# A change to a kernel

A Trainium2 kernel in Tile. Each change is traced through the code before it is run; then its result is given, and at the end why.

## The inputs

From the reference program:

~~~python
D_MODEL = 1024
BATCH = 1
SEQ = 256
DEPTH = 4
HEAD_DIM = 64
N_HEADS = D_MODEL // HEAD_DIM
SWA_KV_HEADS = max(1, N_HEADS // 8)
N_MIXERS = 3
SB_BLOCK = 128
MOBA_BLOCK = 256
MOBA_TOPK = 3
MOBA_QCHUNK = 16
SWA_WINDOW = 128
ROPE_THETA = 10000.0
D_FF = -(-8 * D_MODEL // (3 * 256)) * 256
EPS = 1e-6
kernel_name = "hybrid_sb_moba_swa_adaln_trunk"
_drawn_inputs = setup_inputs
def setup_inputs(seed: int = 0) -> dict:
    key = jax.random.key(seed)
    ks = jax.random.split(key, 20)
    d = D_MODEL
    hd = N_HEADS * HEAD_DIM
    n_sb, n_moba, n_swa = (DEPTH + 2) // 3, (DEPTH + 1) // 3, DEPTH // 3
    def nrm(k, shape, scale):
        return jax.random.normal(k, shape, jnp.float32) * scale
    return {
        "x": nrm(ks[0], (BATCH, SEQ, d), 1.0),
        "c": nrm(ks[1], (BATCH, d), 1.0),
        "ada_w": nrm(ks[2], (DEPTH, d, 6 * d), 0.5 * d ** -0.5),
        "ada_b": nrm(ks[3], (DEPTH, 6 * d), 0.02),
        "norm_gain": 1.0 + nrm(ks[4], (DEPTH, 2, d), 0.02),
        "ffn_w_gate": nrm(ks[5], (DEPTH, d, D_FF), d ** -0.5),
        "ffn_w_up": nrm(ks[6], (DEPTH, d, D_FF), d ** -0.5),
        "ffn_w_down": nrm(ks[7], (DEPTH, D_FF, d), D_FF ** -0.5),
        "sb_w_in": nrm(ks[8], (n_sb, d, 3 * hd), d ** -0.5),
        "sb_w_out": nrm(ks[9], (n_sb, hd, d), hd ** -0.5),
        "moba_w_in": nrm(ks[10], (n_moba, d, 3 * hd), d ** -0.5),
        "moba_qk_gain": 1.0 + nrm(ks[11], (n_moba, 2, HEAD_DIM), 0.02),
        "moba_w_out": nrm(ks[12], (n_moba, hd, d), hd ** -0.5),
        "swa_w_in": nrm(ks[13], (n_swa, d, (N_HEADS + 2 * SWA_KV_HEADS) * HEAD_DIM), d ** -0.5),
        "swa_qk_gain": 1.0 + nrm(ks[14], (n_swa, 2, HEAD_DIM), 0.02),
        "swa_sinks": nrm(ks[15], (n_swa, N_HEADS), 0.5),
        "swa_w_out": nrm(ks[16], (n_swa, hd, d), hd ** -0.5),
    }
def setup_inputs(seed=0):
    import zlib
    import numpy as np
    out = dict(_drawn_inputs(seed))
    spreads = {}
    factors = {'norm_gain': 4.028, 'moba_qk_gain': 8.0, 'swa_qk_gain': 8.0, 'swa_sinks': 200.0}
    for name, (base, spread) in spreads.items():
        noise = np.random.default_rng([zlib.crc32(name.encode()), seed]).standard_normal(out[name].shape)
        drawn = base * np.exp(spread * noise) if base else spread * noise
        out[name] = __import__('jax').numpy.asarray(drawn.astype(out[name].dtype))
    for name, factor in factors.items():
        out[name] = (out[name] * factor).astype(out[name].dtype)
    return out
~~~

## The kernel

This version passes the check below. Lines that stand in the diff are not repeated here, as marked.

~~~python
from contextlib import ExitStack
import numpy as np
import concourse.bass as bass
import concourse.tile as tile
from concourse import mybir
from concourse._compat import with_exitstack
F32 = mybir.dt.float32
F32R = mybir.dt.float32r
BF16 = mybir.dt.bfloat16
AF = mybir.ActivationFunctionType
ALU = mybir.AluOpType
AX = mybir.AxisListType
PSUM = bass.MemoryType.PSUM
P = 128
D = 1024
S = 256
KT = D // P
DEPTH = 4
NH = 16
HD = 64
DFF = 2816
FT = DFF // P
EPS = 1e-6
CH = 2048
NEG = -1.0e30
QK_SCALE = HD ** -0.5
LOG_EXP = "natural_log_exp_and_others"
SILU = "silu_and_others"
MIX = [i % 3 for i in range(DEPTH)]
MOD_ORDER = (
    [(c, k) for k in range(KT) for c in (1, 0)]
    + [(2, k) for k in range(KT)]
# ... lines 33 to 42 stand in the diff
    rawp = sb("raw", 5)
    hip = sb("whi", 3)
    lop = sb("wlo", 3)
    xpool = sb("x", 1)
    hpool = sb("h", 1)
    apool = sb("act", 22)
    opool = sb("tmp", 2)
    small = sb("small", 2)
    pp = ctx.enter_context(tc.tile_pool(name="ps", bufs=1, space=PSUM))
    PBUFS = {"pj": 1, "wo": 2, "z": 2, "at": 2, "o": 1}
    def ptile(tag):
        return pp.tile([P, 512], F32, tag=tag, name=f"ps_{tag}", bufs=PBUFS[tag])
    def atile(dt, name):
        return apool.tile([P, 512], dt, tag="act", name=name)
    total_w = sum(n_chunks(MIX[l]) for l in range(depth))
# ... lines 58 to 88 stand in the diff
            t = rawp.tile([P, CH], F32, tag="raw", name="raw")
            src = wst[e[1]] if e[0] == "w" else ada[e[1] * N_ADA + e[2]]
            nc.sync.dma_start(t, src)
            raws[state["dma"]] = t
            state["dma"] += 1
    def mod_at(l, c, k):
        i = MOD_ORDER.index((c, k))
        if not (l == 0 and i < 2 * KT):
            i = MOD_ORDER.index((c, KT - 1))
        prep(a_event[(l, i // 2)])
        return mod_col(l, c, k)
    def mod_col(l, c, k):
        return mods[l][:, c * KT + k : c * KT + k + 1]
    def ada_chunk(l, i, raw):
        if l not in mods:
            mods[l] = small.tile([P, 48], F32, tag="mod", name="mod")
# ... lines 105 to 114 stand in the diff
        elif cks[1][1] == KT - 1:
            todo = [(c, 0, KT) for c in sorted({c for c, _ in cks})]
        else:
            todo = []
        for c, k, n in todo:
            sl = slice(c * KT + k, c * KT + k + n)
            bsl = slice(l * 48 + sl.start, l * 48 + sl.stop)
            nc.vector.tensor_add(m[:, sl], m[:, sl], adab_sb[:, bsl])
            if c in (1, 4):
                g0 = (l * 2 + (c == 4)) * KT + k
                nc.vector.scalar_tensor_tensor(
                    m[:, sl], m[:, sl], 1.0, gain_sb[:, g0 : g0 + n], ALU.add, ALU.mult
                )
    def prep(n):
        n = min(n, len(events) - 1)
        while state["prep"] <= n:
            i = state["prep"]
            issue(i)
            e, raw = events[i], raws.pop(i)
            if e[0] == "a":
                ada_chunk(e[1], e[2], raw)
            else:
                hi = hip.tile([P, CH], F32R, tag="hi", name="hi")
                lo = lop.tile([P, CH], F32R, tag="lo", name="lo")
# ... lines 139 to 184 stand in the diff
            follow(u, tables["load"])
        tables["users"] = []
    def uses_table(ins):
        if tables["load"] is not None:
            follow(tables["load"], ins)
        tables["users"].append(ins)
        return ins
    acc = {}
    def sumsq(k):
        sq = opool.tile([P, S], F32, tag="sq", name="sq")
        nc.scalar.activation(sq, xT[k], AF.Square)
        if k == 0:
            acc["t"] = sq
        elif k < KT - 1:
            a = opool.tile([P, S], F32, tag="sqa", name="sqa")
            nc.vector.tensor_add(a, acc["t"], sq)
            acc["t"] = a
        if k == KT - 2:
            acc["p"] = ptile("at")
            nc.tensor.matmul(acc["p"][:, :S], mean_w, acc["t"], start=True, stop=False)
        if k == KT - 1:
            nc.tensor.matmul(acc["p"][:, :S], mean_w, sq, start=False, stop=True)
    def norm(l, sub):
        c_scale, c_shift = (1, 0) if sub == 0 else (4, 3)
        rstd = opool.tile([P, S], F32, tag="rstd", name="rstd")
        if sub == 0:
            table_set(LOG_EXP)
        uses_table(nc.scalar.activation(rstd, acc["p"][:, :S], AF.Ln, bias=eps_t))
        uses_table(nc.scalar.activation(rstd, rstd, AF.Exp, scale=-0.5))
        if sub == 1:
            table_set(SILU)
        hh, hl = [], []
        for k in range(KT):
            t = opool.tile([P, S], F32, tag="ht", name="ht")
# ... lines 219 to 230 stand in the diff
        nc.tensor.matmul(ps, whi, alo, start=False, stop=False, skip_group_check=True)
        nc.tensor.matmul(ps, wlo, ahi, start=False, stop=stop, skip_group_check=True)
    def tt3(ps, hhi, hlo, whi, wlo, start, stop):
        nc.tensor.matmul(ps, hhi, whi, start=start, stop=False, skip_group_check=True)
        nc.tensor.matmul(ps, hhi, wlo, start=False, stop=False, skip_group_check=True)
        nc.tensor.matmul(ps, hlo, whi, start=False, stop=stop, skip_group_check=True)
# ... lines 237 to 244 stand in the diff
                k = 2 * c + kk
                for j in range(2):
                    tok = slice(j * P, (j + 1) * P)
                    for n in range(2):
# ... lines 249 to 263 stand in the diff
        v = [[None, None], [None, None]]
        for j in range(2):
            for n in range(2):
                v[j][n] = atile(F32, "v")
                nc.scalar.copy(v[j][n], ps[j][n])
        return v
# ... lines 270 to 276 stand in the diff
            a = a_tiles[hh_]
            pt = ptile("at")
            for b in range(3):
# ... lines 280 to 292 stand in the diff
            rows = slice(hh_ * HD, (hh_ + 1) * HD)
            at = ats[hh_]
            nc.tensor.matmul(po[rows, 0:S], vf(1, h), at[:, P : 3 * P], start=True, stop=False, skip_group_check=True)
            nc.tensor.matmul(po[rows, 0:P], vf(0, h), at[:, 0:P], start=False, stop=True, skip_group_check=True)
        if pair % 2 == 0:
            oT["hi", pair // 2] = atile(F32R, "oth")
            oT["lo", pair // 2] = atile(F32R, "otl")
        cols = slice((pair % 2) * S, (pair % 2 + 1) * S)
        hi, lo = oT["hi", pair // 2][:, cols], oT["lo", pair // 2][:, cols]
        nc.scalar.copy(hi, po[:, :S])
        nc.vector.tensor_sub(lo, po[:, :S], hi.bitcast(F32))
    def o_of(part, k):
        return oT[part, k // 2][:, (k % 2) * S : (k % 2 + 1) * S]
    def out_proj_part(wbase, banks, ks, chunks):
        for k in ks:
            for c in chunks:
                whi, wlo = need(wbase + c)
                for j in range(2):
                    cols = slice(k * S + j * P, k * S + (j + 1) * P)
                    reg = banks[c][:, j * S : (j + 1) * S]
                    mm3(reg, whi[:, cols], wlo[:, cols], o_of("hi", k), o_of("lo", k), k == 0 and j == 0, k == KT - 1)
    def out_proj(l, wbase, last_step):
        banks = {0: ptile("wo"), 1: ptile("wo")}
        out_proj_part(wbase, banks, range(KT - 1), (0, 1))
        last_step()
        out_proj_part(wbase, banks, (KT - 1,), (0, 1))
        for c in (0, 1):
            for j in range(2):
                residual(l, 2, 2 * c + j, banks[c][:, j * S : (j + 1) * S])
        for c in (2, 3):
            bank = ptile("wo")
            whi, wlo = need(wbase + c)
            for j in range(2):
                for k in range(KT):
# ... lines 327 to 361 stand in the diff
                nc.scalar.activation(e, e, AF.Exp, scale=-1.0)
# ... lines 363 to 383 stand in the diff
        nc.sync.dma_start(gt, qkg[which].unsqueeze(0).to_broadcast([P, 2, HD]))
        rc = opool.tile([P, 2, 2, HD], F32, tag="ropec", name="ropec", bufs=1)
        nc.sync.dma_start(rc, ropec)
        tab = opool.tile([P, 2, 2, 2, HD], F32, tag="ropet", name="ropet", bufs=1)
        hf = HD // 2
        for qk in range(2):
            g = gt[:, qk, :]
            for j in range(2):
                nc.vector.tensor_mul(tab[:, j, qk, 0, :], rc[:, j, 0, :], g)
                nc.vector.tensor_mul(tab[:, j, qk, 1, 0:hf], rc[:, j, 1, 0:hf], g[:, hf:HD])
                nc.vector.tensor_mul(tab[:, j, qk, 1, hf:HD], rc[:, j, 1, hf:HD], g[:, 0:hf])
        return tab
    def rope(src, n, tab, j, qk, rstd):
        hf = HD // 2
        s3 = src.rearrange("p (h d) -> p h d", d=HD)
        sq = opool.tile([P, 512], F32, tag="rsq", name="rsq")
        sq3 = sq[:, : n * HD].rearrange("p (h d) -> p h d", d=HD)
        nc.scalar.activation(sq[:, : n * HD], src, AF.Square)
        ss = small.tile([P, 8], F32, tag="ss", name="ss")
        nc.vector.tensor_reduce(ss[:, :n], sq3, AX.X, ALU.add)
        y = atile(F32, "roped")
        y3 = y[:, : n * HD].rearrange("p (h d) -> p h d", d=HD)
        cos = tab[:, j, qk, 0, :].unsqueeze(1).to_broadcast([P, n, HD])
        nc.vector.tensor_mul(y3, s3, cos)
        for f in range(2):
            a, b = slice(f * hf, (f + 1) * hf), slice((1 - f) * hf, (2 - f) * hf)
            sn = tab[:, j, qk, 1, a].unsqueeze(1).to_broadcast([P, n, hf])
            nc.vector.tensor_mul(sq3[:, :, a], s3[:, :, b], sn)
        nc.vector.tensor_add(y3, y3, sq3)
        t = small.tile([P, 8], F32, tag="rst", name="rst")
        nc.vector.tensor_scalar(ss[:, :n], ss[:, :n], 1.0 / HD, EPS, ALU.mult, ALU.add)
        nc.scalar.activation(t[:, :n], ss[:, :n], AF.Ln)
        nc.scalar.activation(t[:, :n], t[:, :n], AF.Exp, scale=-0.5)
        u = small.tile([P, 8], F32, tag="rsu", name="rsu")
        nc.vector.tensor_mul(u[:, :n], ss[:, :n], t[:, :n])
        nc.vector.scalar_tensor_tensor(u[:, :n], u[:, :n], -0.5, t[:, :n], ALU.mult, ALU.mult)
        nc.vector.scalar_tensor_tensor(rstd, u[:, :n], 1.5, t[:, :n], ALU.add, ALU.mult)
        return y
    def softmax(p, q, kk, rows_k, qscale, mask, sink):
        tiles = []
        for hd in range(2):
# ... lines 425 to 431 stand in the diff
            sc = qscale[:, :, h]
            nb = small.tile([P, 2], F32, tag="nb", name="nb")
            es = None
            if sink is None:
                nc.vector.scalar_tensor_tensor(nb, mx, -1.0, sc, ALU.mult, ALU.mult)
            else:
                nc.vector.tensor_mul(mx, mx, sc)
                nc.vector.tensor_scalar(nb, mx, sink[:, h : h + 1], -1.0, ALU.max, ALU.mult)
                es = small.tile([P, 2], F32, tag="es", name="es")
                nc.scalar.activation(es, nb, AF.Exp, bias=sink[:, h : h + 1])
            a = opool.tile([P, 384], F32, tag="a", name="a", bufs=4)
            sm = small.tile([P, 2], F32, tag="sm", name="sm")
            nc.scalar.activation(a[:, 0:S], z[:, 0:S], AF.Exp, scale=sc[:, 0:1], bias=nb[:, 0:1], accum_out=sm[:, 0:1])
            nc.scalar.activation(a[:, S : S + P], z[:, S : S + P], AF.Exp, scale=sc[:, 1:2], bias=nb[:, 1:2], accum_out=sm[:, 1:2])
            if es is not None:
                nc.vector.tensor_add(sm, sm, es)
            nc.vector.reciprocal(sm, sm)
            nc.vector.tensor_scalar_mul(a[:, 0:S], a[:, 0:S], sm[:, 0:1])
            nc.vector.tensor_scalar_mul(a[:, S : S + P], a[:, S : S + P], sm[:, 1:2])
            tiles.append(a)
        return tiles
    def transposed(srcs):
        pt = ptile("at")
        for i, s in enumerate(srcs):
            nc.tensor.transpose(pt[:, i * P : (i + 1) * P], s, ident)
# ... lines 457 to 516 stand in the diff
            nc.scalar.copy(vt[:, j * P : (j + 1) * P], pkv[j][:, P:S])
            r = small.tile([P, 8], F32, tag="rk", name="rk")
            y = rope(pkv[j][:, 0:P], 2, tab, j, 1, r[:, 0:2])
            y3 = y[:, 0:P].rearrange("p (h d) -> p h d", d=HD)
            d = atile(F32, "kdup")
            d4 = d[:, 0:S].rearrange("p (h c d) -> p h c d", h=2, d=HD)
            for c in range(2):
                nc.vector.tensor_mul(d4[:, :, c, :], y3, r[:, 0:2].unsqueeze(2).to_broadcast([P, 2, HD]))
# ... lines 525 to 541 stand in the diff
            finish(p - 1)
        out_proj(l, wbase + 5, lambda: finish(7))
    def ffn(l, wbase, hh, hl):
        ahi = [atile(F32R, "ahi") for _ in range(FT // 2)]
        alo = [atile(F32R, "alo") for _ in range(FT // 2)]
        tags = ["pj", "z", "z", "at"]
        def evac(f, ps):
            cols = slice((f % 2) * S, (f % 2 + 1) * S)
            hi, lo = ahi[f // 2][:, cols], alo[f // 2][:, cols]
            s = opool.tile([P, S], F32, tag="silu", name="silu")
            uses_table(nc.scalar.activation(s, ps[:, 0:S], AF.Silu))
            nc.vector.tensor_mul(s, s, ps[:, S : 2 * S])
            nc.scalar.copy(hi, s)
            nc.vector.tensor_sub(lo, s, hi.bitcast(F32))
        banks = [ptile(tags[0]), ptile(tags[1])]
        ws = [need(wbase), need(wbase + 1, 1)]
        for k in range(KT):
            for c in range(2):
                for j in range(2):
                    cols = slice(k * S + j * P, k * S + (j + 1) * P)
                    mm3(banks[c][:, j * S : (j + 1) * S], ws[c][0][:, cols], ws[c][1][:, cols], hh[k], hl[k], k == 0 and j == 0, k == KT - 1)
        for c in range(2):
            evac(c, banks[c])
        for f in range(2, FT):
            whi, wlo = need(wbase + f)
            ps = ptile(tags[f % 4])
            for j in range(2):
                for k in range(KT):
                    cols = slice(k * S + j * P, k * S + (j + 1) * P)
                    mm3(ps[:, j * S : (j + 1) * S], whi[:, cols], wlo[:, cols], hh[k], hl[k], k == 0, k == KT - 1)
            evac(f, ps)
        for dt in range(KT):
            ps = ptile("wo")
            for k in range(FT):
                i = dt * FT + k
                whi, wlo = need(wbase + FT + i // 16)
                cols = slice((i % 16) * P, (i % 16 + 1) * P)
                half = slice((k % 2) * S, (k % 2 + 1) * S)
                mm3(ps[:, :S], whi[:, cols], wlo[:, cols], ahi[k // 2][:, half], alo[k // 2][:, half], k == 0, k == FT - 1)
            if l + 1 < depth:
                residual(l, 5, dt, ps[:, :S])
            else:
                nc.vector.scalar_tensor_tensor(xT[dt], ps[:, :S], mod_at(l, 5, dt), xT[dt], ALU.mult, ALU.add)
                nc.sync.dma_start(out[dt], xT[dt])
    for k in range(KT):
        sumsq(k)
    prep(3)
    wbase = 0
    for l in range(depth):
        hh, hl = norm(l, 0)
        (sb_layer, moba_layer, swa_layer)[MIX[l]](l, wbase, hh, hl)
        wbase += layer_w[l] - FT - FT // 2
        hh, hl = norm(l, 1)
        ffn(l, wbase, hh, hl)
        wbase += FT + FT // 2
def _k_major(w, ks):
    n = w.shape[1]
    t = w.reshape(-1, ks, P, n).transpose(0, 2, 1, 3)
    return t.reshape(t.shape[0], P, ks * n)
def _weights(inp, depth=DEPTH):
# ... lines 602 to 626 stand in the diff
        for f in range(FT):
            gu = np.concatenate([inp[n][l][:, f * P : (f + 1) * P] for n in ("ffn_w_gate", "ffn_w_up")], 1)
            out += list(_k_major(gu, KT))
        dn = inp["ffn_w_down"][l].reshape(FT, P, KT, P).transpose(2, 0, 1, 3).reshape(FT // 2, 16, P, P)
        out += list(dn.transpose(0, 2, 1, 3).reshape(FT // 2, P, CH))
    return np.ascontiguousarray(np.stack(out))
def _arrays(inp, depth=DEPTH):
    arr = {}
    arr["wst"] = _weights(inp, depth)
    aw = []
    for l in range(depth):
        tiles = inp["ada_w"][l].T.reshape(6, KT, P, D)
# ... lines 639 to 648 stand in the diff
    inv = f32(1.0) / (f32(10000.0) ** (np.arange(0, HD, 2, dtype=f32) / f32(HD)))
    ang = (np.arange(S, dtype=f32)[::-1, None] * inv[None, :]).astype(f32)
    cos, sin = np.cos(ang).astype(f32), np.sin(ang).astype(f32)
    tab = np.stack([np.concatenate([cos, cos], 1), np.concatenate([-sin, sin], 1)], 1)
# ... lines 653 to 667 stand in the diff
    arrays = _arrays({k: np.asarray(v) for k, v in inputs.items()})
    nc = bacc.Bacc("TRN2", target_bir_lowering=False, num_devices=1)
    args = [
        nc.dram_tensor(n, arrays[n].shape, mybir.dt.from_np(arrays[n].dtype), kind="ExternalInput").ap() for n in _NAMES
    ]
    args.append(nc.dram_tensor("out", (KT, P, S), F32, kind="ExternalOutput").ap())
    with tile.TileContext(nc) as tc:
        trunk(tc, *args)
    r = run_bass_kernel_spmd(nc, [arrays], core_ids=[0])
    got = r.results[0]["out"]
    return np.ascontiguousarray(got.reshape(D, S).T[::-1])[None]
~~~

## The check

Each version is built for the chip and then run in the instruction-level simulator with its race detector on. The run must end, and the outputs must be finite and agree with the reference within bounds. A version can fail by a data race, a semaphore race, a deadlock, NaN or inf, wrong values, a read of memory that it has not written, or a refusal by the build. The simulator fills memory that was never written with NaN and refuses most reads of bytes that still belong to an earlier tile. Tile gives a tile its slot at its first write; tiles of one tag take their slots in the order in which the code first writes them, while other ready work may be reordered; a deadlock over slots is found when the kernel is built.

## Change 1, to the kernel above

~~~diff
--- before.py
+++ after.py
@@ -33,10 +33,12 @@
     + [(c, k) for k in range(KT) for c in (4, 3)]
     + [(5, k) for k in range(KT)]
 )
+MIXER_ADA = {3: 20}
+FFN_ADA = [16, 16, 8, 0]
 def n_chunks(kind):
     return {0: 4 + 8 + 4, 1: 4 + 8 + 4, 2: 4 + 1 + 4}[kind] + FT + FT // 2
 @with_exitstack
-def trunk(ctx: ExitStack, tc, wst, ada, xin, cin, adab, gain, qkg, sinks, ropec, consts, scanreset, maskb, out, depth=DEPTH):
+def trunk(ctx: ExitStack, tc, wst, ada, xin, cin, small0, small1, masks, qkg, sinks, ropec, out, depth=DEPTH):
     nc = tc.nc
     sb = lambda name, bufs: ctx.enter_context(tc.tile_pool(name=name, bufs=bufs))
     cpool = sb("const", 1)
@@ -58,31 +60,40 @@
     layer_w = [n_chunks(MIX[l]) for l in range(depth)]
     N_ADA = len(MOD_ORDER) // 2
     events = []
+    queue = [("a", l, i) for l in range(depth) for i in range(N_ADA)]
     w = 0
     for l in range(depth):
-        queue = [("a", 0, i) for i in range(N_ADA)] if l == 0 else []
-        queue += [("a", l + 1, i) for i in range(N_ADA)] if l + 1 < depth else []
         n_att = layer_w[l] - FT - FT // 2
-        for i in range(layer_w[l]):
-            if l == 0 and i < 4:
-                take, before = 2, True
-            elif i < n_att:
-                take, before = (1 if l == 0 or i % 3 == 2 else 0), False
-            else:
-                take, before = -(-len(queue) // (layer_w[l] - i)), False
-            ads, queue = queue[:take], queue[take:]
-            events += ads + [("w", w)] if before else [("w", w)] + ads
-            w += 1
-        assert not queue
+        if l == 0:
+            for i in range(KT):
+                events += [queue.pop(0), ("w", w)]
+                w += 1
+        done = KT if l == 0 else 0
+        for slots, last in ((n_att - done, (l, MIXER_ADA.get(l, 20))), (FT + FT // 2, (l + 1, FFN_ADA[l]))):
+            n_ada = sum(e[1:] < last for e in queue)
+            for i in range(slots):
+                events.append(("w", w))
+                w += 1
+                at = lambda i: min(n_ada, max(i * n_ada // slots, min(4, i) if slots > FT else 0))
+                for _ in range(at(i + 1) - at(i)):
+                    events.append(queue.pop(0))
+    assert not queue
     w_event = {e[1]: n for n, e in enumerate(events) if e[0] == "w"}
     a_event = {(e[1], e[2]): n for n, e in enumerate(events) if e[0] == "a"}
     raws = {}
     split = {}
     mods = {}
-    state = {"dma": 0, "prep": 0}
+    state = {"dma": 0, "prep": 0, "after": {}}
     cact = cpool.tile([P, D], F32, name="cact")
-    adab_sb = cpool.tile([P, DEPTH * 48], F32, name="adab")
-    gain_sb = cpool.tile([P, DEPTH * 2 * KT], F32, name="gain")
+    def follow(a, b):
+        tc.add_manual_dep(
+            b.ins, a.ins.name,
+            mybir.DependencyInfo(mybir.DependencyClass.NoSync, mybir.DependencyReason.DATA),
+            reason="table set order",
+        )
+    def filler(engine, ins):
+        if engine in state["after"]:
+            follow(state["after"][engine], ins)
     def issue(n):
         while state["dma"] <= min(n, len(events) - 1):
             e = events[state["dma"]]
@@ -105,10 +116,10 @@
         m = mods[l]
         for j in range(2):
             c, k = MOD_ORDER[2 * i + j]
-            nc.vector.scalar_tensor_tensor(
+            filler("v", nc.vector.scalar_tensor_tensor(
                 raw[:, j * D : (j + 1) * D], raw[:, j * D : (j + 1) * D], 1.0, cact,
                 ALU.mult, ALU.mult, accum_out=mod_col(l, c, k),
-            )
+            ))
         cks = [MOD_ORDER[2 * i], MOD_ORDER[2 * i + 1]]
         if l == 0 and i < KT:
             todo = [(c, k, 1) for c, k in cks]
@@ -139,46 +150,39 @@
                 H = CH // 2
                 for j in range(2):
                     cols = slice(j * H, (j + 1) * H)
-                    nc.scalar.copy(hi[:, cols], raw[:, cols])
-                    nc.vector.tensor_sub(lo[:, cols], raw[:, cols], hi[:, cols].bitcast(F32))
+                    filler("s", nc.scalar.copy(hi[:, cols], raw[:, cols]))
+                    filler("v", nc.vector.tensor_sub(lo[:, cols], raw[:, cols], hi[:, cols].bitcast(F32)))
                 split[e[1]] = (hi, lo)
             state["prep"] += 1
             issue(i + 4)
     def need(wi, ahead=2):
         prep(w_event[min(wi + ahead, total_w - 1)])
         return split[wi]
-    issue(0)
     craw = rawp.tile([P, CH], F32, tag="raw", name="raw")
     nc.sync.dma_start(craw[:, :D], cin.to_broadcast([P, D]))
-    xT = []
-    for k in range(KT):
-        t = xpool.tile([P, S], F32, name=f"x{k}")
-        nc.sync.dma_start(t, xin[k])
-        xT.append(t)
-    nc.sync.dma_start(adab_sb, adab)
-    nc.sync.dma_start(gain_sb, gain)
-    con = cpool.tile([P, 3 * P], F32, name="con")
-    nc.sync.dma_start(con, consts)
-    ident, mean_w, strict_T = (con[:, i * P : (i + 1) * P] for i in range(3))
-    scan_reset_sb = cpool.tile([P, 384], F32, name="scanreset")
-    nc.sync.dma_start(scan_reset_sb, scanreset)
-    nc.sync.dma_start(craw[:, D : D + S], maskb)
+    early = cpool.tile([P, P + DEPTH * 64], F32, name="early")
+    nc.sync.dma_start(early, small0)
+    mean_w = early[:, 0:P]
+    adab_sb = early[:, P : P + DEPTH * 48]
+    gain_sb = early[:, P + DEPTH * 48 :]
+    xall = xpool.tile([P, KT * S], F32, name="x")
+    nc.sync.dma_start(xall, xin)
+    xT = [xall[:, k * S : (k + 1) * S] for k in range(KT)]
+    issue(2)
+    late = cpool.tile([P, P + 384], F32, name="late")
+    nc.sync.dma_start(late, small1)
+    ident, scan_reset = late[:, 0:P], late[:, P:]
+    nc.sync.dma_start(craw[:, D : D + 3 * P], masks)
     identb = cpool.tile([P, P], BF16, name="identb")
     nc.vector.tensor_copy(identb, ident)
-    window_b = cpool.tile([P, S], BF16, name="windowb")
-    nc.vector.tensor_copy(window_b, craw[:, D : D + S])
-    causal_b = window_b[:, 0:P]
+    mask_b = cpool.tile([P, 3 * P], BF16, name="maskb")
+    nc.vector.tensor_copy(mask_b, craw[:, D : D + 3 * P])
+    causal_b, window_b, strict_b = mask_b[:, 0:P], mask_b[:, 0 : 2 * P], mask_b[:, 2 * P :]
     eps_t = cpool.tile([P, 1], F32, name="eps")
     nc.vector.memset(eps_t, EPS)
     sink_sb = cpool.tile([P, NH], F32, name="sinks")
     nc.sync.dma_start(sink_sb, sinks.to_broadcast([P, NH]))
     tables = {"users": [nc.scalar.activation(cact, craw[:, :D], AF.Silu)], "load": None}
-    def follow(a, b):
-        tc.add_manual_dep(
-            b.ins, a.ins.name,
-            mybir.DependencyInfo(mybir.DependencyClass.NoSync, mybir.DependencyReason.DATA),
-            reason="table set order",
-        )
     def table_set(name):
         tables["load"] = nc.scalar.preload_act_table_set(name)
         for u in tables["users"]:
@@ -219,12 +223,14 @@
             nc.vector.scalar_tensor_tensor(t, xT[k], mod_at(l, c_scale, k), rstd, ALU.mult, ALU.mult)
             hi = hpool.tile([P, S], F32R, tag=f"hh{k}", name="hh")
             lo = hpool.tile([P, S], F32R, tag=f"hl{k}", name="hl")
-            nc.scalar.activation(hi, t, AF.Identity, bias=mod_at(l, c_shift, k))
-            nc.vector.scalar_tensor_tensor(
+            ins_hi = nc.scalar.activation(hi, t, AF.Identity, bias=mod_at(l, c_shift, k))
+            ins_lo = nc.vector.scalar_tensor_tensor(
                 lo, t, mod_at(l, c_shift, k), hi.bitcast(F32), ALU.add, ALU.subtract
             )
             hh.append(hi)
             hl.append(lo)
+            last = {"s": ins_hi, "v": ins_lo}
+        state["after"] = last
         return hh, hl
     def mm3(ps, whi, wlo, ahi, alo, start, stop):
         nc.tensor.matmul(ps, whi, ahi, start=start, stop=False, skip_group_check=True)
@@ -237,8 +243,8 @@
     def residual(l, c_gate, dt, ps):
         nc.vector.scalar_tensor_tensor(xT[dt], ps, mod_at(l, c_gate, dt), xT[dt], ALU.mult, ALU.add)
         sumsq(dt)
-    def wide_proj(wbase, hh, hl):
-        ps = [[ptile("pj"), ptile("wo")], [ptile("wo"), ptile("z")]]
+    def wide_proj(wbase, hh, hl, tags):
+        ps = [[ptile(tags[0]), ptile(tags[1])], [ptile(tags[2]), ptile(tags[3])]]
         for c in range(4):
             whi, wlo = need(wbase + c)
             for kk in range(2):
@@ -249,15 +255,15 @@
                         cols = slice(kk * D + n * 512, kk * D + (n + 1) * 512)
                         tt3(ps[j][n], hh[k][:, tok], hl[k][:, tok], whi[:, cols], wlo[:, cols], k == 0, k == KT - 1)
         return ps
-    def half_proj(wbase, hh, hl):
-        ps = [ptile("wo"), ptile("wo")]
+    def half_proj(wbase, hh, hl, tags):
+        ps = [ptile(tags[0]), ptile(tags[1])]
         for c in range(2):
             whi, wlo = need(wbase + c)
-            for kk in range(4):
-                k = 4 * c + kk
-                cols = slice(kk * 512, (kk + 1) * 512)
-                for j in range(2):
-                    tok = slice(j * P, (j + 1) * P)
+            for j in range(2):
+                tok = slice(j * P, (j + 1) * P)
+                for kk in range(4):
+                    k = 4 * c + kk
+                    cols = slice(kk * 512, (kk + 1) * 512)
                     tt3(ps[j], hh[k][:, tok], hl[k][:, tok], whi[:, cols], wlo[:, cols], k == 0, k == KT - 1)
         return ps
     def evac_v(ps):
@@ -270,7 +276,7 @@
     def v_of(v, j, h):
         return v[j][h // 8][:, (h % 8) * HD : (h % 8 + 1) * HD]
     oT = {}
-    def apply_v(pair, a_tiles, vf, masked):
+    def apply_v(pair, a_tiles, vf):
         po = ptile("o")
         ats = []
         for hh_ in range(2):
@@ -280,13 +286,10 @@
                 blk = slice(b * P, (b + 1) * P)
                 nc.tensor.transpose(pt[:, blk], a[:, blk], ident)
             at = opool.tile([P, 384], F32, tag="aT", name="aT", bufs=3)
-            if masked:
-                src = pt[:, 0:384].rearrange("p (b t) -> p b t", t=P)[:, 0::2, :]
-                dst = at[:, 0:384].rearrange("p (b t) -> p b t", t=P)[:, 0::2, :]
-                nc.vector.tensor_mul(dst, src, strict_T.unsqueeze(1).to_broadcast([P, 2, P]))
-                nc.scalar.copy(at[:, P : 2 * P], pt[:, P : 2 * P])
+            if hh_ == 0:
+                nc.scalar.copy(at, pt[:, :384])
             else:
-                nc.scalar.copy(at, pt[:, :384])
+                nc.vector.tensor_copy(at, pt[:, :384])
             ats.append(at)
         for hh_ in range(2):
             h = 2 * pair + hh_
@@ -327,35 +330,52 @@
                     cols = slice(k * S + j * P, k * S + (j + 1) * P)
                     mm3(bank[:, j * S : (j + 1) * S], whi[:, cols], wlo[:, cols], o_of("hi", k), o_of("lo", k), k == 0, k == KT - 1)
                 residual(l, 2, 2 * c + j, bank[:, j * S : (j + 1) * S])
-    def scores(ps, q, k, rows, mask=None):
-        m = mask is not None
-        nc.tensor.matmul(ps[:, 0:S], q[rows, 0:P], k[rows, 0:S], start=True, stop=not m, skip_group_check=True)
-        nc.tensor.matmul(ps[:, S : S + P], q[rows, P:S], k[rows, P:S], start=False, stop=not m, skip_group_check=True)
-        if m:
-            nc.tensor.matmul(ps[:, 0 : mask.shape[1]], identb, mask, start=False, stop=True, skip_group_check=True)
-            nc.tensor.matmul(ps[:, S : S + P], identb, causal_b, start=False, stop=True, skip_group_check=True)
+    def scores(ps, q, k, rows, mask, diag):
+        nc.tensor.matmul(ps[:, 0:S], q[rows, 0:P], k[rows, 0:S], start=True, stop=False, skip_group_check=True)
+        nc.tensor.matmul(ps[:, S : S + P], q[rows, P:S], k[rows, P:S], start=False, stop=False, skip_group_check=True)
+        nc.tensor.matmul(ps[:, 0 : mask.shape[1]], identb, mask, start=False, stop=True, skip_group_check=True)
+        nc.tensor.matmul(ps[:, S : S + P], identb, diag, start=False, stop=True, skip_group_check=True)
     def sb_layer(l, wbase, hh, hl):
-        v = evac_v(wide_proj(wbase, hh, hl))
         qk = {}
         at = {}
-        def proj(p):
+        def evac_qk(p, ps):
+            t = opool.tile([P, 512], F32, tag="qkT", name="qkT", bufs=4)
+            nc.scalar.activation(t[:, 0:S], ps[:, 0:S], AF.Copy, scale=QK_SCALE)
+            nc.vector.tensor_copy(t[:, S : 2 * S], ps[:, S : 2 * S])
+            qk[p] = t
+        pq = [ptile(t) for t in ("pj", "z", "z", "at")]
+        pv = [[ptile("wo"), ptile("wo")], [ptile("o"), ptile("at")]]
+        for k in range(KT):
+            whi, wlo = need(wbase + k)
+            for p in range(4):
+                for j in range(2):
+                    cols = slice(D + p * S + j * P, D + p * S + (j + 1) * P)
+                    mm3(pq[p][:, j * S : (j + 1) * S], whi[:, cols], wlo[:, cols], hh[k], hl[k], k == 0 and j == 0, k == KT - 1)
+            for j in range(2):
+                tok = slice(j * P, (j + 1) * P)
+                for n in range(2):
+                    cols = slice(n * 512, (n + 1) * 512)
+                    tt3(pv[j][n], hh[k][:, tok], hl[k][:, tok], whi[:, cols], wlo[:, cols], k == 0, k == KT - 1)
+        for p in range(4):
+            evac_qk(p, pq[p])
+        v = evac_v(pv)
+        open_proj = {}
+        def proj(p, j):
             whi, wlo = need(wbase + 4 + p)
-            ps = ptile("pj")
-            for j in range(2):
-                for k in range(KT):
-                    cols = slice(k * S + j * P, k * S + (j + 1) * P)
-                    mm3(ps[:, j * S : (j + 1) * S], whi[:, cols], wlo[:, cols], hh[k], hl[k], k == 0, k == KT - 1)
-            q = opool.tile([P, S], F32, tag="qT", name="qT")
-            kk = opool.tile([P, S], F32, tag="kT", name="kT")
-            nc.scalar.activation(q, ps[:, 0:S], AF.Copy, scale=QK_SCALE)
-            nc.scalar.copy(kk, ps[:, S : 2 * S])
-            qk[p] = (q, kk)
+            if j == 0:
+                open_proj[p] = ptile("pj")
+            ps = open_proj[p]
+            for k in range(KT):
+                cols = slice(k * S + j * P, k * S + (j + 1) * P)
+                mm3(ps[:, j * S : (j + 1) * S], whi[:, cols], wlo[:, cols], hh[k], hl[k], k == 0, k == KT - 1)
+            if j == 1:
+                evac_qk(p, open_proj.pop(p))
         def weights(p):
-            q, kk = qk.pop(p)
+            t = qk.pop(p)
             tiles = []
             for hd in range(2):
                 z = ptile("z")
-                scores(z, q, kk, slice(hd * HD, (hd + 1) * HD))
+                scores(z, t[:, 0:S], t[:, S : 2 * S], slice(hd * HD, (hd + 1) * HD), strict_b, strict_b)
                 zz = z[:, 0:384]
                 e = opool.tile([P, 384], F32, tag="e", name="e", bufs=3)
                 nc.scalar.activation(e, zz, AF.Abs)
@@ -363,21 +383,21 @@
                 nc.scalar.activation(e, e, AF.Ln, bias=1.0)
                 nc.vector.scalar_tensor_tensor(e, zz, 0.0, e, ALU.max, ALU.add)
                 a = opool.tile([P, 384], F32, tag="a", name="a", bufs=4)
-                nc.vector.tensor_tensor_scan(a, scan_reset_sb, e, 0.0, ALU.mult, ALU.add)
+                nc.vector.tensor_tensor_scan(a, scan_reset, e, 0.0, ALU.mult, ALU.add)
                 nc.vector.tensor_sub(a, zz, a)
                 nc.scalar.activation(a, a, AF.Exp)
                 tiles.append(a)
             at[p] = tiles
         def finish(p):
-            apply_v(p, at.pop(p), lambda j, h: v_of(v, j, h), True)
+            apply_v(p, at.pop(p), lambda j, h: v_of(v, j, h))
+        halves = [(p, j) for p in range(4, 8) for j in range(2)]
         for p in range(8):
-            proj(p)
-            if p >= 2:
-                finish(p - 2)
-            if p >= 1:
-                weights(p - 1)
-        weights(7)
-        finish(6)
+            weights(p)
+            for _ in range(2 if p == 0 else 1):
+                if halves:
+                    proj(*halves.pop(0))
+            if p:
+                finish(p - 1)
         out_proj(l, wbase + 12, lambda: finish(7))
     def rope_tables(which):
         gt = opool.tile([P, 2, HD], F32, tag="qkg", name="qkg", bufs=1)
@@ -425,7 +445,7 @@
             h = 2 * p + hd
             rows = slice(hd * HD, (hd + 1) * HD)
             z = ptile("z")
-            scores(z, q, kk, rows, mask)
+            scores(z, q, kk, rows, mask, causal_b)
             mx = small.tile([P, 2], F32, tag="mx", name="mx")
             nc.vector.tensor_reduce(mx[:, 0:1], z[:, 0:S], AX.X, ALU.max)
             nc.vector.tensor_reduce(mx[:, 1:2], z[:, S : S + P], AX.X, ALU.max)
@@ -457,60 +477,57 @@
         return pt
     def moba_layer(l, wbase, hh, hl):
         tab = rope_tables(0)
-        v = evac_v(wide_proj(wbase, hh, hl))
         qs = small.tile([P, 2, NH], F32, tag="qscale", name="qscale")
         q, k = {}, {}
-        def proj_q(n):
-            ps = half_proj(wbase + 4 + 4 * n, hh, hl)
-            for j in range(2):
-                r = small.tile([P, 8], F32, tag="rq", name="rq")
-                q[j, n] = rope(ps[j], 8, tab, j, 0, r)
-                nc.vector.tensor_scalar_mul(qs[:, j, 8 * n : 8 * n + 8], r, QK_SCALE)
-        def proj_k(n):
-            ps = half_proj(wbase + 6 + 4 * n, hh, hl)
-            for j in range(2):
-                r = small.tile([P, 8], F32, tag="rk", name="rk")
-                y = rope(ps[j], 8, tab, j, 1, r)
-                y3 = y.rearrange("p (h d) -> p h d", d=HD)
-                nc.vector.tensor_mul(y3, y3, r.unsqueeze(2).to_broadcast([P, 8, HD]))
-                k[j, n] = y
+        def rope_q(n, j, ps):
+            r = small.tile([P, 8], F32, tag="rq", name="rq")
+            q[j, n] = rope(ps, 8, tab, j, 0, r)
+            nc.vector.tensor_scalar_mul(qs[:, j, 8 * n : 8 * n + 8], r, QK_SCALE)
+        def rope_k(n, j, ps):
+            r = small.tile([P, 8], F32, tag="rk", name="rk")
+            y = rope(ps, 8, tab, j, 1, r)
+            y3 = y.rearrange("p (h d) -> p h d", d=HD)
+            nc.vector.tensor_mul(y3, y3, r.unsqueeze(2).to_broadcast([P, 8, HD]))
+            k[j, n] = y
         at = {}
         def weights(p):
             n, cols = p // 4, slice((p % 4) * P, (p % 4 + 1) * P)
             pt = transposed([q[0, n][:, cols], q[1, n][:, cols], k[0, n][:, cols], k[1, n][:, cols]])
-            qk = opool.tile([P, 512], F32, tag="qkT", name="qkT")
-            nc.vector.tensor_copy(qk, pt)
+            qk = opool.tile([P, 512], F32, tag="qkT", name="qkT", bufs=4)
+            nc.scalar.copy(qk, pt)
             at[p] = softmax(p, qk[:, 0:S], qk[:, S : 2 * S], None, qs, causal_b, None)
         def finish(p):
-            apply_v(p, at.pop(p), lambda j, h: v_of(v, j, h), False)
-        proj_q(0)
-        proj_k(0)
-        proj_q(1)
+            apply_v(p, at.pop(p), lambda j, h: v_of(v, j, h))
+        ps = wide_proj(wbase, hh, hl, ("pj", "wo", "wo", "o"))
+        for j in range(2):
+            rope_k(0, j, ps[j][1])
+            rope_q(0, j, ps[j][0])
+        pv = wide_proj(wbase + 4, hh, hl, ("z", "z", "at", "at"))
+        v = evac_v(pv)
         weights(0)
+        pq = half_proj(wbase + 8, hh, hl, ("wo", "wo"))
+        for j in range(2):
+            rope_q(1, j, pq[j])
         weights(1)
         finish(0)
-        proj_k(1)
+        pk = half_proj(wbase + 10, hh, hl, ("pj", "wo"))
+        for j in range(2):
+            rope_k(1, j, pk[j])
         for p in range(2, 8):
             weights(p)
             finish(p - 1)
         out_proj(l, wbase + 12, lambda: finish(7))
     def swa_layer(l, wbase, hh, hl):
         tab = rope_tables(1)
-        ps = wide_proj(wbase, hh, hl)
         qs = small.tile([P, 2, NH], F32, tag="qscale", name="qscale")
         q = {}
-        whi, wlo = need(wbase + 4)
-        pkv = [ptile("z"), ptile("at")]
+        whi, wlo = need(wbase)
+        pkv = [ptile("z"), ptile("z")]
         for k in range(KT):
             cols = slice(k * S, (k + 1) * S)
             for j in range(2):
                 tok = slice(j * P, (j + 1) * P)
                 tt3(pkv[j][:, :S], hh[k][:, tok], hl[k][:, tok], whi[:, cols], wlo[:, cols], k == 0, k == KT - 1)
-        for n in range(2):
-            for j in range(2):
-                r = small.tile([P, 8], F32, tag="rq", name="rq")
-                q[j, n] = rope(ps[j][n], 8, tab, j, 0, r)
-                nc.vector.tensor_scalar_mul(qs[:, j, 8 * n : 8 * n + 8], r, QK_SCALE)
         vt = atile(F32, "vkv")
         kd = []
         for j in range(2):
@@ -525,17 +542,25 @@
             kd.append(d)
         pt = transposed([kd[0][:, 0:P], kd[1][:, 0:P], kd[0][:, P:S], kd[1][:, P:S]])
         kT = atile(F32, "kTdup")
-        nc.vector.tensor_copy(kT, pt)
+        nc.scalar.copy(kT, pt)
+        def proj_q(n, tags):
+            ps = half_proj(wbase + 1 + 2 * n, hh, hl, tags)
+            for j in range(2):
+                r = small.tile([P, 8], F32, tag="rq", name="rq")
+                q[j, n] = rope(ps[j], 8, tab, j, 0, r)
+                nc.vector.tensor_scalar_mul(qs[:, j, 8 * n : 8 * n + 8], r, QK_SCALE)
         at = {}
         def weights(p):
             n, cols = p // 4, slice((p % 4) * P, (p % 4 + 1) * P)
             pt = transposed([q[0, n][:, cols], q[1, n][:, cols]])
-            qT = opool.tile([P, S], F32, tag="qT", name="qT")
-            nc.vector.tensor_copy(qT, pt[:, :S])
+            qT = opool.tile([P, 512], F32, tag="qkT", name="qkT", bufs=4)[:, 0:S]
+            nc.scalar.copy(qT, pt[:, :S])
             kk = kT[:, (p // 4) * S : (p // 4 + 1) * S]
             at[p] = softmax(p, qT, kk, None, qs, window_b, sink_sb)
         def finish(p):
-            apply_v(p, at.pop(p), lambda j, h: vt[:, j * P + (h // 8) * HD : j * P + (h // 8 + 1) * HD], False)
+            apply_v(p, at.pop(p), lambda j, h: vt[:, j * P + (h // 8) * HD : j * P + (h // 8 + 1) * HD])
+        proj_q(0, ("wo", "wo"))
+        proj_q(1, ("pj", "o"))
         weights(0)
         for p in range(1, 8):
             weights(p)
@@ -602,25 +627,25 @@
     out = []
     for l in range(depth):
         kind, j = l % 3, l // 3
+        pair = lambda w, p: w[:, np.r_[p * P : (p + 1) * P, D + p * P : D + (p + 1) * P]]
         if kind == 0:
             w = inp["sb_w_in"][j]
-            out += list(_k_major(w[:, 2 * D :], 2))
-            for p in range(8):
-                cols = np.r_[p * P : (p + 1) * P, D + p * P : D + (p + 1) * P]
-                out += list(_k_major(w[:, cols], KT))
+            out += list(_k_major(np.concatenate([w[:, 2 * D :]] + [pair(w, p) for p in range(4)], 1), 1))
+            for p in range(4, 8):
+                out += list(_k_major(pair(w, p), KT))
             wo = inp["sb_w_out"][j]
         elif kind == 1:
             w = inp["moba_w_in"][j]
+            out += list(_k_major(w[:, np.r_[0:512, D : D + 512]], 2))
             out += list(_k_major(w[:, 2 * D :], 2))
-            for n in range(2):
-                for b in range(2):
-                    c0 = b * D + n * 512
-                    out += list(_k_major(w[:, c0 : c0 + 512], 4))
+            out += list(_k_major(w[:, 512:D], 4))
+            out += list(_k_major(w[:, D + 512 : 2 * D], 4))
             wo = inp["moba_w_out"][j]
         else:
             w = inp["swa_w_in"][j]
-            out += list(_k_major(w[:, :D], 2))
             out += list(_k_major(w[:, D:], KT))
+            out += list(_k_major(w[:, :512], 4))
+            out += list(_k_major(w[:, 512:D], 4))
             wo = inp["swa_w_out"][j]
         for c in range(4):
             out += list(_k_major(wo[:, c * S : (c + 1) * S], KT))
@@ -639,10 +664,11 @@
         for i in range(0, len(MOD_ORDER), 2):
             aw.append(np.concatenate([tiles[MOD_ORDER[i]], tiles[MOD_ORDER[i + 1]]], 1))
     arr["ada"] = np.ascontiguousarray(np.stack(aw))
-    arr["xin"] = np.ascontiguousarray(inp["x"][0, ::-1].T.reshape(KT, P, S))
+    arr["xin"] = np.ascontiguousarray(inp["x"][0, ::-1].T.reshape(KT, P, S).transpose(1, 0, 2).reshape(P, KT * S))
     arr["cin"] = np.ascontiguousarray(inp["c"].reshape(1, D))
-    arr["adab"] = np.ascontiguousarray(inp["ada_b"].reshape(DEPTH * 48, P).T)
-    arr["gain"] = np.ascontiguousarray(inp["norm_gain"].reshape(DEPTH * 2 * KT, P).T)
+    adab = inp["ada_b"].reshape(DEPTH * 48, P).T
+    gain = inp["norm_gain"].reshape(DEPTH * 2 * KT, P).T
+    arr["small0"] = np.ascontiguousarray(np.concatenate([np.full((P, P), 1.0 / D, np.float32), adab, gain], 1))
     arr["qkg"] = np.ascontiguousarray(np.concatenate([inp["moba_qk_gain"], inp["swa_qk_gain"]], 0))
     arr["sinks"] = np.ascontiguousarray(inp["swa_sinks"].reshape(1, NH))
     f32 = np.float32
@@ -653,15 +679,14 @@
     arr["ropec"] = np.ascontiguousarray(tab.reshape(2, P, 2, HD).transpose(1, 0, 2, 3))
     r, c = np.arange(P)[:, None], np.arange(P)[None, :]
     eye = (r == c).astype(f32)
-    arr["consts"] = np.concatenate([eye, np.full((P, P), 1.0 / D, f32), (r > c).astype(f32)], 1)
     causal = np.where(c >= r, 0.0, NEG).astype(f32)
     window = np.where(c < r, 0.0, NEG).astype(f32)
-    pos = np.concatenate([np.arange(S), np.arange(P)])[None, :]
-    reset = (pos != np.arange(P)[:, None] + 1).astype(f32)
-    arr["scanreset"] = reset
-    arr["maskb"] = np.concatenate([causal, window], 1)
+    strict = np.where(c > r, 0.0, NEG).astype(f32)
+    reset = np.broadcast_to((np.arange(384) != S).astype(f32), (P, 384))
+    arr["small1"] = np.ascontiguousarray(np.concatenate([eye, reset], 1))
+    arr["masks"] = np.concatenate([causal, window, strict], 1)
     return arr
-_NAMES = ["wst", "ada", "xin", "cin", "adab", "gain", "qkg", "sinks", "ropec", "consts", "scanreset", "maskb"]
+_NAMES = ["wst", "ada", "xin", "cin", "small0", "small1", "masks", "qkg", "sinks", "ropec"]
 def kernel(**inputs):
     import concourse.bacc as bacc
     from concourse.bass_utils import run_bass_kernel_spmd
~~~

### Trace

1. The diff in order.
 - Event list: new `MIXER_ADA`, `FFN_ADA`, a global `queue`, and `a, w` pairs for layer 0.
 - `state["after"]`, with `filler` adding NoSync edges to `ada_chunk` and split instructions.
 - Constants merged into `early`, `late` and `mask_b`; x becomes one tile `xall`.
 - `norm` records its last two instructions.
 - `wide_proj` and `half_proj` take tags; `half_proj` swaps its loops.
 - `apply_v` loses its mask; `scores` always masks.
 - `sb_layer` opens eight banks over 8 combined weight chunks; `proj` goes in halves; the scan reset is new.
 - `moba_layer` and `swa_layer` are reordered; `qkT` gets bufs 4, `qT`/`kT` go.
 - Host arrays and `_NAMES` follow.

2. Event counts. `N_ADA` is 24. Layer 0 starts a0 w0 ... a7 w7. The mixer's remaining 8 slots take chunks 8..19 (12). The FFN's 33 slots take 4 of layer 0 plus 16 of layer 1. Layer 1 takes 4, then 4+16. Layer 2 has 9 mixer slots with 4, then FFN 4+8. Layer 3 takes 12 in 16 slots, then 4. The total is 8+12+20+4+20+4+12+12+4 = 96 = 4*24, so `assert not queue` holds.

3. Are chunks ready without running weights too far ahead? Gates (2,k) need chunk 11, norm 2 needs chunk 19, gates (5,k) need chunk 23. Layer 3 is the tightest mixer: chunk 11 is its fourth, after slot 6, while `out_proj` is at slot 12. Chunk 19 follows w15 of the mixer, already used. Chunks 20..23 come in the first four FFN slots, because of `min(4, i)`. The next layer's chunk 7 lies within the previous FFN in every layer. No later `mod_at` forces a weight past the window.

4. The first norm is different. `mod_at(0,1,7)` preps event 14, which writes w0..w6 into `hi`/`lo` with 3 slots each, before any matmul that reads them in code. Is there a slot cycle? Split w3 waits for release of w0, whose readers are the k=0 matmuls. Those need hh[0], hl[0] and w0, not w3. The raw pool has 5 slots: at worst a7 (event 14) waits for the slot of event 9 = w4, which needs w1 released, hence matmuls k=1, hence a1 (event 2). In general hh[k] waits at worst for w(k-3) split, that for w(k-6). The indices fall strictly; no cycle. Because ready work is reordered and a slot is taken at first write, the matmuls coded after the norm may go ahead.

5. Could PSUM block those matmuls? They need pj, z, z, at, wo, wo, o, at: 1+2+2+2+1 = 8 banks, exactly `PBUFS`. The norm's `acc["p"]` holds one `at`, released after the `Ln` read, which precedes every hh. The second `at` then gets it. Closed.

6. Could a `filler` edge close a loop? `state["after"]` is empty during the first norm, so w0..w6 carry none. w7 is prepped by `need` at k=5 and follows ins_hi/ins_lo of k=7. Those need at worst the matmuls of k=1. In later norms the preps inside follow the previous norm, since `state["after"]` is set after the loop. All such edges point forward.

7. Bits in the shared banks. `pq[p]` gets start at k=0, j=0 only; the j=1 half then finds clear bits and overwrites. By the Trainium skill's PSUM page, `first_mm` clears a bank's bits, not its data, so this is sound. In `proj`, j=1 starts again after j=0 has finished: its data stays. `pv` banks each hold one full 512-column group. Swapping `half_proj` keeps k rising per bank.

8. Weight layout. `_k_major(...,1)` on 1024+4*256 = 2048 columns gives 8 chunks: V at 0:1024, pair p at D+256p, q then k. The code reads `D + p * S + j * P`. Pairs 4..7 sit at chunks 8..11, read by `wbase + 4 + p`. MoBA puts q heads 0-7 beside k heads 0-7, so ps[j][0] is q and ps[j][1] is k; then V at +4, q at +8, k at +10. SWA puts 256 kv columns in one chunk, then q at +1 and +3, out at +5. All counts match `n_chunks`.

9. `proj` halves. p=0 does (4,0),(4,1); p=1 (5,0); p=2 (5,1); p=3 (6,0); p=4 (6,1); p=5 (7,0); p=6 (7,1); p=7 none. weights(5) comes after p=2, weights(6) after p=4, weights(7) after p=6: each `qk` exists. Weight 9 is read at p=1 and p=2 while prep reaches 11, three slots. `qkT` has 4 buffers; tile 4 follows weights(0). `a` has 4 and at most two pairs live.

10. Does masking before the scan give the same numbers? Strict allows c > r, the transpose of the old r > c. At a masked place z is about -1e30: Abs 1e30, exp(-1e30) = 0, Ln(1) = 0, max(z,0) = 0, so e = 0. The scan adds zero until column r+1, where the old reset restarted the sum. Column S is multiplied by 0, restarting the second query block. Then a = -1e30 minus a finite sum, exp gives 0. Row 127 of the last block is all masked and gives zeros. No inf minus inf arises.

11. Constants. `early` is 128+192+64 = 384 columns and small0 concatenates the same; `late` is 512 = eye plus reset; masks fill craw 1024:1408 and are copied before craw's release. `window_b` keeps causal then window. `_NAMES` matches the signature. Space: qT+kT+qkT was 2+2+4 KiB, now 8 KiB; constants shrink, x stays 8 KiB.

12. PSUM reuse and engines in MoBA and SWA: pj, wo, wo, o then z, z, at, at; `transposed` takes `at` after `evac_v`. SWA holds z, z, then wo, wo, pj, o, with `po` after rope reads. Act tiles in MoBA: 8 roped + 4 v + 8 oT = 20 of 22. Copies out of PSUM are on scalar or vector, F32, which the Trainium skill's PSUM page permits.

13. Weighing. The riskiest new access is the `hi` write for w3 inside the first norm, ahead in code of w0's readers; it is closed by `mod_at(0, ., k)` waiting only on its own chunk, so the k=0 matmuls can run. No fault was found; a pass is forecast, with a slot deadlock as the residual risk.

Verdict before the run: it passes the check (chance of passing: 84 in 100).

### Result

The version passed the check.

## Why change 1 passed

A near version deadlocked:

~~~text
DeadlockException: Deadlock detected!
Tile hi_13645 (needed by I-13647, InstTensorCopy from kernel.py::152) is waiting for a slot of tag 'hi' (without tag= or offset=, a tile's tag is its name) of pool 'whi' (bufs=3); all of that tag's slots are held by hi_13551, hi_13611, hi_13637.
Tile ps_wo_13761 (needed by I-13762, InstMatmult from kernel.py::235) is waiting for a slot of tag 'wo' of pool 'ps' (bufs=2); all of that tag's slots are held by ps_wo_13550, ps_wo_13692.
[cut]
~~~

From that version to this one:

~~~diff
--- before.py
+++ after.py
@@ -75,5 +75,6 @@
                 events.append(("w", w))
                 w += 1
-                for _ in range((i + 1) * n_ada // slots - i * n_ada // slots):
+                at = lambda i: min(n_ada, max(i * n_ada // slots, min(4, i) if slots > FT else 0))
+                for _ in range(at(i + 1) - at(i)):
                     events.append(queue.pop(0))
     assert not queue
~~~

The easiest place to break is the last FFN. `mod_at(l, 5, dt)` preps up to ada chunk 23, and every weight listed before that event is split into `hi`, which has 3 slots. In layer 3 only 4 chunks remain for 33 slots. The near version's `i * n_ada // slots` puts the fourth after the last weight. The first down-projection result then asks for all remaining weights before its own evacuation can run.

The message fits this (its tiles are matched by code order, so likely). `ps_wo_13550` is dt 0 and `hi_13551` is down chunk 2. `hi_13611` and `hi_13637` are chunks 3 and 4, and `hi_13645` is chunk 5, waiting for chunk 2. Chunk 2 is read up to dt 2, k 3, whose bank waits for the `wo` slot of dt 0. That bank is held until chunk 23 arrives, behind chunk 5.

In the passing version `min(4, i) if slots > FT` gives `at(4)` = 4, so chunk 23 follows the fourth FFN weight. The rule comes from the code and the message: preparation is in list order, and a slot must not wait for a reader that itself needs work behind it in that order which cannot get its own slot first.

On a chip. No chip run of this version is shown, and a pass in the simulator leaves that open.

The trace in hindsight. The forecast was right. Step 3 decided it: chunks 20..23 come in the first four FFN slots "because of `min(4, i)`". It did not work out what an even spread would do: in layer 3 the fourth chunk would fall at slot 33. One detail of step 3 is false: layer 3 is not the tightest mixer for chunk 11. In layer 0 the mixer's 12 chunks are spread over its last 8 slots, so chunk 11 follows w10, the eleventh weight, against the sixth in layer 3. That is still ahead of `out_proj` at w12, so the conclusion stands. The result settles the slot doubts of steps 4, 5 and 6 for the build, and the numbers of steps 7, 8 and 10 within the check's bounds. Step 13 named the first norm's w3 write as the riskiest access; the near run shows the last FFN's gate chunk as the place that breaks, which step 3 had already closed. No step rested on left-out lines.

To carry over. When side work is spread through one in-order preparation list, find for each consumer the position of its last item, in every layer. Then check that the entries before it need no more slots than can be freed without that consumer.
